# A change to a kernel

A Trainium2 kernel in raw Bass. Each change is traced through the code before it is run; then its result is given, and at the end why.

## The inputs

From the reference program:

~~~python
D_MODEL = 4096
BATCH = 1
SEQ = 256
DEPTH = 1
MLA_HEADS = 16
Q_LORA_RANK = 1024
KV_LORA_RANK = 512
QK_NOPE_DIM = 128
QK_ROPE_DIM = 64
QK_HEAD_DIM = QK_NOPE_DIM + QK_ROPE_DIM
V_HEAD_DIM = 128
MLA_WIDTH = MLA_HEADS * V_HEAD_DIM
ROPE_THETA = 10000.0
Q_BLOCK = 128
DIL_GROUPS = ((128, 1), (512, 4), (2048, 16))
N_DIL_GROUPS = 3
DSWA_HEADS_PER_GROUP = 8
DSWA_HEADS = N_DIL_GROUPS * DSWA_HEADS_PER_GROUP
DSWA_HEAD_DIM = 128
DSWA_QKV_WIDTH = DSWA_HEADS * DSWA_HEAD_DIM
DSWA_WIDTH = DSWA_HEADS_PER_GROUP * DSWA_HEAD_DIM
REL_BUCKETS = 32
REL_MAX_DISTANCE = 1024
DEEPNORM_ALPHA = (2.0 * DEPTH) ** 0.25
DEEPNORM_BETA = (8.0 * DEPTH) ** -0.25
LN_EPS = 1e-5
RMS_EPS = 1e-6
NEG_INF = -1e30
IN_SPLITS = (
    Q_LORA_RANK,
    KV_LORA_RANK + QK_ROPE_DIM,
    DSWA_QKV_WIDTH,
    DSWA_QKV_WIDTH,
    DSWA_QKV_WIDTH,
    MLA_WIDTH,
    DSWA_WIDTH,
    D_MODEL,
    D_MODEL,
)
IN_WIDTH = sum(IN_SPLITS)
DSWA_V_START = IN_OFFSETS[3]
~~~

The reference program's inputs, by name, type and shape:

~~~text
x: float32 [1, 256, 4096]
emb_ln_g: float32 [4096]
emb_ln_b: float32 [4096]
rel_bias: float32 [32, 24]
w_in: float32 [1, 4096, 22080]
q_a_norm_g: float32 [1, 1024]
w_q_b: float32 [1, 1024, 3072]
kv_a_norm_g: float32 [1, 512]
w_kv_b: float32 [1, 512, 4096]
w_o_mla: float32 [1, 2048, 4096]
w_o_dswa: float32 [1, 1024, 4096]
w_out: float32 [1, 4096, 4096]
ln_g: float32 [1, 4096]
ln_b: float32 [1, 4096]
~~~

## The kernel

This version passes the check below. Parts that the changes do not touch are left out, as marked.

~~~python
import numpy as np
from contextlib import ExitStack, contextmanager
import concourse.bass as bass
from concourse import mybir
F32 = mybir.dt.float32
F32R = mybir.dt.float32r
ALU = mybir.AluOpType
ACT = mybir.ActivationFunctionType
AX = mybir.AxisListType
P = 128
D = 4096
SEQ = 256
TT = SEQ // P
Q_RANK, KV_RANK = 1024, 512
MLA_HEADS, NOPE, ROPE, HD = 16, 128, 64, 128
# ... lines 16 to 19 left out
DS_W = GH * HD
QKV_W = NG * DS_W
# ... lines 22 to 27 left out
COL_DQ = COL_KVA + KV_RANK + ROPE
COL_DK = COL_DQ + QKV_W
COL_DV = COL_DK + QKV_W
COL_GM = COL_DV + QKV_W
COL_GD = COL_GM + MLA_W
COL_RM = COL_GD + DS_W
COL_RD = COL_RM + D
# ... lines 35 to 38 left out
CW = 512
RING = 4
XPARTS = D // CW
AHEAD = 3
Z_CUTS = (0, 2, 4, 8, 16, 24, 32)
WARM = 3
# ... lines 45 to 55 stand in the diff
def is_seven(g):
    return g % QUADS in SEVEN
def sevens_before(g):
# ... lines 59 to 64 stand in the diff
def rope_table():
    inv = np.float32(1.0) / (np.float32(10000.0) ** (np.arange(0, ROPE, 2, dtype=np.float32) / np.float32(ROPE)))
# ... lines 67 to 84 left out
class Chunk:
    def __init__(self, w, col, per, left, slots, kt, width, side):
        self.w, self.col, self.per, self.left = w, col, per, left
        self.slots, self.kt, self.width, self.side = slots, kt, width, side
class Section:
    def __init__(self, name, turns, chunks):
        self.name, self.turns, self.chunks = name, turns, chunks
        self.per_slot, self.per_chunk = sum(c.slots for c in chunks), len(chunks)
def sections():
    def full(col, per, side, w="in"):
        return Chunk(w, col, per, "h", KT // 2, 2, CW, side)
    def unit(u, per, side):
        return [Chunk("qb", UNIT_Q * u, per * UNIT_Q, "qa", 4, 2, UNIT_Q, side),
                Chunk("kvb", CW * u, per * CW, "kva", 4, 1, CW, side + "_kv")]
# ... lines 99 to 105 left out
    body.append(full(COL_DQ + CW, COL_RM - (COL_DQ + CW), "mix"))
    out = [
        Section("start", None,
                [full(COL_QA, 0, "hT")]
# ... lines 110 to 117 stand in the diff
        Section("dswa", 2, body),
        Section("merge0", None, [
            Chunk("om", 0, 0, "am", 8, 2, CW, "rm"),
            Chunk("od", 0, 0, "b", 4, 2, CW, "ym")]),
        Section("merge", 6, [
# ... lines 123 to 130 stand in the diff
        Section("out7", None, [full(7 * CW, 0, "fin6", "out")]),
    ]
    slot = chunk = 0
    for s in out:
        s.slot0, s.chunk0 = slot, chunk
# ... lines 136 to 140 left out
SECTIONS, NSLOTS, NCHUNKS = sections()
SEC = {s.name: s for s in SECTIONS}
def at(i, per, base):
    return base if i is None else i * per + base
# ... lines 145 to 149 left out
        with nc.Fori(0, section.turns, engines=(engine.engine,), hint_back_edge=True) as i:
# ... lines 151 to 153 left out
    for ci, c in enumerate(section.chunks):
# ... lines 155 to 159 left out
        self.engine, self.sem, self.n, self.i, self.per = engine, sem, 0, None, 0
# ... lines 161 to 185 left out
def program(nc, x, emb_g, emb_b, rel_bias, w_in, qa_g, w_qb, kva_g, w_kvb, w_om, w_od, w_out, ln_g, ln_b, out):
# ... lines 187 to 190 left out
    blocks_d = nc.dram_tensor("pair_blocks", (2 * PAIRS, P, TT, CW), F32).ap()
    bias_rows_d = nc.dram_tensor("bias_rows", (NG * GH, PITCH), F32).ap()
    with ExitStack() as ctx:
        K = 1024
        base = (nc.sbuf_base + 31) // 32 * 32
        OPER = base
        RINGS = OPER + 64 * K
        R_A = RINGS + 48 * K
        R_B = R_A + 32 * K
        R_C = R_B + 16 * K
        SMALL = R_C + 32 * K
        def sb(name, at_, shape, dt=F32):
            return nc.alloc_sbuf_tensor_at(name, shape, dt, offset=at_).ap()
        oper_hi = sb("oper_hi", OPER, [P, KT, SEQ], F32R)
        oper_lo = sb("oper_lo", OPER + 32 * K, [P, KT, SEQ], F32R)
# ... lines 206 to 219 left out
        q_raw = [sb(f"q_raw{n}", at_, [P, 4, CW]) for n, at_ in enumerate((R_B, R_B + 8 * K, RINGS + 32 * K, RINGS + 40 * K))]
        q_low = [sb(f"q_low{n}", at_, [P, 4, CW], F32R) for n, at_ in enumerate((R_B, R_B + 8 * K, RINGS + 32 * K, RINGS + 40 * K))]
        q_hi = [sb(f"q_hi{n}", at_, [P, 7, CW], F32R) for n, at_ in enumerate((R_C, RINGS, RINGS + 14 * K))]
        q_sum = [sb(f"q_sum{n}", R_C + 32 * K + 3328 + n * 6 * K, [P, 3, CW]) for n in range(2)]
        q_sum_low = [sb(f"q_sum_low{n}", R_C + 32 * K + 3328 + n * 6 * K, [P, 3, CW], F32R) for n in range(2)]
        c_first = sb("c_first", R_A + 28 * K, [P, 2, CW])
        c_sb = [c_first[:, 0, :], c_first[:, 1, :], sb("c_third", R_C + 14 * K, [P, CW]), sb("c_fourth", RINGS + 28 * K, [P, CW])]
# ... lines 227 to 229 left out
        b_lo = sb("b_lo", R_B + 8 * K, [P, GH, SEQ], F32R)
# ... lines 231 to 236 stand in the diff
        q_sb = sb("q_sb", R_C + 24 * K, [P, TT, 2, QHD])
        v_sb = sb("v_sb", R_C + 27 * K, [P, TT, 2, HD])
        qn_hi = sb("qn_hi", R_C + 29 * K, [P, 2, SEQ], F32R)
        a_sb = sb("a_sb", R_C, [P, TT, CW])
        dv_sb = sb("dv_sb", R_C + 4 * K, [P, TT, CW])
        dqT = sb("dqT", R_C + 8 * K, [P, QUAD, SEQ])
        dkT = sb("dkT", R_C + 12 * K, [P, QUAD, SEQ])
# ... lines 244 to 250 stand in the diff
        ident = sb("ident", o, [P, P])
# ... lines 252 to 262 left out
        TAIL = o + 3328
# ... lines 264 to 283 left out
        sig_m = sb("sig_m", TAIL, [P, TT, CW])
        sig_d = sb("sig_d", TAIL + 4 * K, [P, TT, CW])
# ... lines 286 to 291 left out
        acc = [ctx.enter_context(nc.psum_tensor(f"acc{n}", [P, TT, CW], F32)) for n in range(2)]
        BK = [ctx.enter_context(nc.psum_tensor(f"bank{n}", [P, CW], F32)) for n in range(4)]
        bA, bB, bC, bD = BK
        def sem(name):
            return ctx.enter_context(nc.semaphore(name))
        w_loaded = [sem(f"w_loaded{n}") for n in range(RING)]
        w_hi_ready, w_lo_ready, slot_done, acc_free = (sem(n) for n in ("w_hi_ready", "w_lo_ready", "slot_done", "acc_free"))
        x_loaded = [sem(f"x_loaded{n}") for n in range(XPARTS)]
        consts_loaded, bias_in = sem("consts_loaded"), sem("bias_in")
        vector_step, pool_step, sqrt_ready, var_ready = (sem(n) for n in ("vector_step", "pool_step", "sqrt_ready", "var_ready"))
        gains_ps, gains_ready = sem("gains_ps"), sem("gains_ready")
        z_ready, hT_ps, hT_hi, hT_val, hT_lo = (sem(n) for n in ("z_ready", "hT_ps", "hT_hi", "hT_val", "hT_lo"))
# ... lines 304 to 310 stand in the diff
                             "qk_lo_ready", "scores", "negmax", "probs_ready", "probsT_ps", "probsT0", "probsT1", "o_ps",
                             "gated_ready", "gT_ps", "am_hi_ready", "am_lo_ready"))
        (dT_ps, dTA_ready, dTB_ready, dscores, dnegmax, dprobs_ready, dprobsT_ps, dprobsT_ready, do_ps, do_ready,
         mdiff_ready, mexp_ready, mix_ready, bT_ps, b_hi_ready, b_lo_ready) = (
            sem(n) for n in ("dT_ps", "dTA_ready", "dTB_ready", "dscores", "dnegmax", "dprobs_ready", "dprobsT_ps",
                             "dprobsT_ready", "do_ps", "do_ready", "mdiff_ready", "mexp_ready", "mix_ready", "bT_ps",
# ... lines 317 to 325 stand in the diff
        (t_step, t_made, t_hi_ready, t_lo_ready, sum_step, sums_ready, q_hi_ready, q_lo_ready, quad_done, p1_out, u_done, c_done,
         c_gated, blocks_stored, fourth_stored, raw_free, sig_m_loaded, sig_d_loaded) = (
            sem(n) for n in ("t_step", "t_made", "t_hi_ready", "t_lo_ready", "sum_step", "sums_ready", "q_hi_ready", "q_lo_ready",
                             "quad_done", "p1_out", "u_done", "c_done", "c_gated", "blocks_stored", "fourth_stored", "raw_free",
                             "sig_m_loaded", "sig_d_loaded"))
        emb_loaded, x_again, ln_g_loaded = ([sem(f"{name}{n}") for n in range(2)] for name in ("emb_loaded", "x_again", "ln_g_loaded"))
# ... lines 332 to 353 left out
        def chunk_index(section, i, ci):
            return at(i, section.per_chunk, section.chunk0 + ci)
        def wait_slot_done(engine, section, i, n):
            engine.wait_ge(slot_done, at(i, section.per_slot, section.slot0 + n + 1))
# ... lines 358 to 363 stand in the diff
                return [c for c, ci, j, m in slots_of(s) if m == n][0]
# ... lines 365 to 370 left out
        def _(sp):
            for n in range(XPARTS):
                cols = slice(n * D // XPARTS, (n + 1) * D // XPARTS)
                sp.dma_start(x_sb[:, :, cols], x_rows[:, :, cols]).then_inc(x_loaded[n], 16)
            sp.wait_ge(x_loaded[XPARTS - 4], 16)
            def quad_loads():
                for g in range(NQ):
                    p, q = g // QUADS, g % QUADS
                    if g == 0:
                        sp.wait_ge(rows_stored, 16)
                    elif g in (2, 3):
                        sp.wait_ge(slot_done, SEC["start"].per_slot - (2 if g == 2 else 0))
                    elif g >= RAWS and is_seven(g - RAWS):
# ... lines 384 to 392 stand in the diff
                    quad_loads()
                with turns(nc, sp, s) as i:
                    first = [c.col if i is None else sp.snap(i * c.per + c.col) for c in s.chunks]
                    bare = [m for c, _, j, m in slots_of(s) if i is not None and j == 0 and c.col == 0]
                    for c, ci, j, n in slots_of(s):
                        if n not in bare:
                            wait_before_rewrite(sp, w_lo_ready, s, i, n + 1 if n + 1 in bare else n)
                        if s.name == "gates" and n == 3:
                            sp.wait_ge(quad_done, NQ - 1)
                        rows = weights[c.w][j * c.kt * P:(j + 1) * c.kt * P]
# ... lines 403 to 409 left out
        def _(pe):
            def product(s, i, c, ci, j, n):
# ... lines 412 to 414 left out
                hi, lo = left[c.left]
# ... lines 416 to 426 left out
                ins.then_inc(slot_done, 1)
            def three(y, hi, lo, wh, wl, start, stop):
                pe.matmul(y, hi, wh, start=start, stop=False)
                pe.matmul(y, hi, wl, start=False, stop=False)
                return pe.matmul(y, lo, wh, start=False, stop=stop)
            def direct_quad(p, q):
                g = p * QUADS + q
                raw_lo, hi = q_low[g % RAWS], q_hi[g % HIS]
                banks = direct_banks(p)
                pe.wait_ge(q_lo_ready, splits_before(g + 1))
                for i in range(2):
                    for t in range(TT):
# ... lines 439 to 443 left out
                        for a in range(2):
                            k = 2 * q + a
                            ins = three(banks[2 * i + t], oper_hi[:, k, tok(t)], oper_lo[:, k, tok(t)], hi[:, 2 * a + i, :],
                                        raw_lo[:, 2 * a + i, :], q == 0 and a == 0, q == QUADS - 1 and a == 1)
                ins.then_inc(quad_done, 1)
            def seven_quad(p, q):
                g, n = p * QUADS + q, SEVEN.index(q)
                raw_lo, hi = q_low[g % RAWS], q_hi[g % HIS]
                sum_lo = q_sum_low[sevens_before(g) % 2]
                first, last = n == 0, n == len(SEVEN) - 1
                p2, p3, p4, x = direct_banks(p)
                p1, p6, p7, p5 = mixed_banks(p)
                if p == 0 and first:
                    pe.wait_ge(acc_free, 4)
# ... lines 458 to 465 left out
                three(p4, t_hi[:, n, 3, :], t_lo[:, n, 3, :], hi[:, 3, :], raw_lo[:, 3, :], False, False).then_inc(raw_free, 1)
# ... lines 467 to 633 left out
            def side(s, i, c, ci, j):
# ... lines 635 to 648 left out
                elif c.side == "qa1":
                    if j == 6:
                        pe.wait_ge(normed, 2)
# ... lines 652 to 658 stand in the diff
                    unit = i if i is not None else MLA_HEADS // 2 - (1 if c.side == "mla_last" else 2)
                    mla_side(step, unit + 1, unit * 2 + 1, unit * 2 + SEC["mla"].chunk0)
                elif c.side[:3] == "att":
                    att(int(c.side[3]), i, j, chunk_index(s, i, ci))
                elif c.side == "mix" and j in (8, 9):
                    if j == 8:
                        pe.wait_ge(mix_ready, at(i, 1, 1))
                    for hh in range(2):
                        for t in range(TT):
                            ins = pe.transpose(BK[j - 8][:, hh * SEQ + t * P:hh * SEQ + (t + 1) * P],
                                               o_sb[:, 0, t, 2 * (j - 8) + hh, :], ident)
# ... lines 670 to 676 stand in the diff
                            ins = pe.transpose(BK[j - 2][:, hh * SEQ + t * P:hh * SEQ + (t + 1) * P],
                                               ym[:, t, f * P:(f + 1) * P], ident)
                    ins.then_inc(mT_ps, 1)
# ... lines 680 to 730 left out
        def _(act):
# ... lines 732 to 744 left out
            def hT_pair(b):
                act.wait_ge(hT_ps, b + 1)
                for a in range(2):
# ... lines 748 to 750 left out
                    act.activation(h_val[:, k % 4, :], BK[b % 4][:, a * SEQ:(a + 1) * SEQ], ACT.Identity,
                                   scale=gains[:, k:k + 1], bias=gains[:, KT + k:KT + k + 1]).then_inc(hT_val, 1)
# ... lines 753 to 757 left out
                                   accum_out=stat[:, 4 + t:5 + t]).then_inc(sumsq_ready, 1)
            def t_high(n):
                act.wait_ge(t_made, n + 1)
                act.activation(t_hi[:, n, :, :], t_val[:, :, :], ACT.Copy).then_inc(t_hi_ready, 1)
            def quad_high(g):
                r, h = g % RAWS, g % HIS
                if g >= HIS:
                    act.wait_ge(quad_done, g - HIS + 1)
                elif g == 1:
                    act.wait_ge(w_lo_ready, SEC["start"].per_slot)
                elif g == 2:
                    act.wait_ge(slot_done, SEC["start"].per_slot - 1)
# ... lines 770 to 776 stand in the diff
            def first_product_out(p):
                act.wait_ge(quad_done, p * QUADS + QUADS - 1)
                if p:
                    act.wait_ge(fourth_stored, 16 * p)
# ... lines 781 to 787 stand in the diff
                for g in range(NQ):
                    p, q = g // QUADS, g % QUADS
# ... lines 790 to 796 stand in the diff
                for n in range(AHEAD):
                    split_hi(SEC["gates"], None, SEC["gates"].chunks[0], n)
                gate_pair(PAIRS - 1)
# ... lines 800 to 851 left out
            def side(s, i, c, ci, j, n):
# ... lines 853 to 861 left out
                elif c.side == "kva1":
# ... lines 863 to 869 left out
                    if j == 8:
                        act.wait_ge(kpe_ps, 1)
                        act.activation(kpeT[0:ROPE, :], bC[0:ROPE, 0:SEQ], ACT.Copy).then_inc(kpe_hi_ready, 1)
                elif c.side == "qa1":
                    if j == 1:
                        act.wait_ge(acc_free, 4)
                        sums_of_squares(qa_sb, Q_RANK, 1)
                    if j == 3:
# ... lines 878 to 890 stand in the diff
                    heads = bass.ds(unit * 2, 2) if i is not None else slice(2 * unit, 2 * unit + 2)
                    mla_side(step, unit + 1, unit * 2 + 1, am_hi[:, heads, :])
                elif c.side[:3] == "att":
                    att(int(c.side[3]), i, j)
                elif c.side == "mix":
                    if j == 0:
                        wait_slot_done(act, s, i, n - 1)
                        act.activation(gate_sb[:, :, :], acc[(s.chunk0 + ci - 1) % 2][:, :, :], ACT.Sigmoid).then_inc(gate_sig, 1)
                    if j == 1:
                        act.wait_ge(mdiff_ready, at(i, 1, 1))
                        act.activation(wgt[:, :, :], wgt[:, :, :], ACT.Exp).then_inc(mexp_ready, 1)
                    if j in (8, 9):
# ... lines 903 to 926 stand in the diff
                    act.activation(ln_rows_sb[:, cols], ln_raw[:, cols], ACT.Copy).then_inc(ln_hi, 1)
            act.wait_ge(gains_ps, 1)
            act.activation(gains[:, :], bD[:, 0:NV], ACT.Copy).then_inc(gains_ready, 1)
# ... lines 930 to 960 left out
        def _(dve):
# ... lines 962 to 998 left out
            def t_values(n):
# ... lines 1000 to 1008 left out
                dve.tensor_tensor(t1, b11, b12, ALU.subtract).then_inc(t_step, 1)
# ... lines 1010 to 1013 left out
                dve.tensor_tensor(t4, b21, t2, ALU.subtract).then_inc(t_made, 1)
                dve.sem_inc(t_step, 1)
            def t_low(n):
                dve.wait_ge(t_hi_ready, n + 1)
                dve.tensor_tensor(t_lo[:, n, :, :], t_val[:, :, :], t_hi[:, n, :, :].bitcast(F32), ALU.subtract).then_inc(t_lo_ready, 1)
# ... lines 1019 to 1025 stand in the diff
                a21 = raw[:, 1:2, :].broadcast_to([P, 2, CW])
                dve.tensor_tensor(out_[:, 0:2, :], a21, raw[:, 3::-3, :], ALU.add).then_inc(sum_step, 1)
                dve.wait_ge(sum_step, 2 * m + 1)
                dve.tensor_tensor(out_[:, 2, :], out_[:, 0, :], raw[:, 0, :], ALU.add).then_inc(sum_step, 1)
                dve.wait_ge(sum_step, 2 * m + 2)
                dve.tensor_tensor(raw[:, 1, :], out_[:, 2, :], raw[:, 2, :], ALU.add).then_inc(sums_ready, 1)
            def quad_low(g):
                r, h = g % RAWS, g % HIS
                dve.wait_ge(q_hi_ready, splits_before(g) + 1)
                dve.tensor_tensor(q_low[r], q_raw[r], q_hi[h][:, 0:4, :].bitcast(F32), ALU.subtract).then_inc(q_lo_ready, 1)
                if is_seven(g):
                    m = sevens_before(g) % 2
                    dve.wait_ge(q_hi_ready, splits_before(g) + 2)
                    dve.tensor_tensor(q_sum_low[m], q_sum[m], q_hi[h][:, 4:7, :].bitcast(F32), ALU.subtract).then_inc(q_lo_ready, 1)
            def mixed_out(p):
# ... lines 1041 to 1043 left out
                dve.tensor_tensor(c1, c0, p6, ALU.subtract).then_inc(u_done, 1)
# ... lines 1045 to 1096 left out
            def silu(dst, src, sigmoids):
                dve.wait_ge(gate_sig, sigmoids)
                dve.tensor_tensor(dst, dst, src, ALU.mult).then_inc(acc_free, 1)
            def mla_side(step, unit1, head1, gate, am_h, am_l):
# ... lines 1101 to 1130 left out
                elif step == 7:
                    dve.wait_ge(am_hi_ready, unit1)
                    dve.tensor_tensor(am_l, bA[:, :].rearrange("p (a b) -> p a b", a=2), am_h.bitcast(F32),
# ... lines 1134 to 1147 stand in the diff
                ins.then_inc(acc_free, 1)
            def att(g, s, i, j):
                kw = SEQ if g == 0 else P
                if j == 2:
                    for n, (dst, bank) in enumerate(((dkT, bB), (dqT, bD))):
                        dve.wait_ge(dT_ps, at(i, 4 * NG, 4 * g + 2 * n + 2))
                        dve.tensor_copy(dst[:, 2:4, :], bank[:, :].rearrange("p (a b) -> p a b", a=2)).then_inc(dTB_ready, 1)
# ... lines 1155 to 1180 left out
            def side(s, i, c, ci, j, n):
                prev = acc[(s.chunk0 + ci - 1) % 2]
# ... lines 1183 to 1196 left out
                elif c.side == "kva1":
# ... lines 1198 to 1204 left out
                    if j == 8:
                        dve.wait_ge(kpe_hi_ready, 1)
                        dve.tensor_tensor(kpeT[ROPE:P, :], bC[0:ROPE, 0:SEQ], kpeT[0:ROPE, :].bitcast(F32),
                                          ALU.subtract).then_inc(kpe_lo_ready, 1)
                elif c.side == "qa0":
                    if j == 0:
                        evacuate(s, i, n, [(qa_sb[:, :, 0:CW], prev[:, :, :])])
                    if j == 2:
                        half = (ROWLEN + 1) // 2
                        dve.wait_ge(rows_ps, 1)
                        dve.tensor_copy(rowsb[:, half:ROWLEN], bB[0:NG * GH, 0:ROWLEN - half]).then_inc(rows_ready2, 1)
                elif c.side == "qa1":
                    if j in (3, 4, 5):
                        scale_latent(qa_sb, Q_RANK, 2, j - 3)
                    if 6 <= j < 10:
# ... lines 1220 to 1229 stand in the diff
                    if j == 0 and c.side != "mla_kv":
                        evacuate_kv(s, i, n)
                    unit = i if i is not None else MLA_HEADS // 2 - (1 if c.side == "mla_last" else 2)
# ... lines 1233 to 1239 left out
                elif c.side[:3] == "att":
                    if j == 0:
                        evacuate(s, i, n, [(a_sb, prev[:, :, :])])
# ... lines 1243 to 1259 stand in the diff
                        dve.wait_ge(sig_m_loaded, at(i, 16, 16 if i is not None else 16 * GATE_PAIRS))
                    dve.tensor_tensor(ym, prev[:, :, :], sig_m, ALU.mult).then_inc(acc_free, 1)
# ... lines 1262 to 1280 stand in the diff
                    rows_again(i, int(c.side[3]) + 1, (j - 8) // 2)
                elif c.side[:3] == "fin" and j == 3:
                    residual(s, i, n - j, int(c.side[3]), prev)
# ... lines 1284 to 1421 left out
            def last_root(t):
# ... lines 1423 to 1438 left out
                hi, lo = (shift_cols[:, t, :].rearrange("p (u v) -> p u v", u=2)[:, :, n] for n in range(2))
# ... lines 1440 to 1461 left out
        def _(pool):
# ... lines 1463 to 1477 left out
            def load_bias(quad, head):
# ... lines 1479 to 1484 left out
                for t in range(TT if g == 0 else 1):
                    n = TT if g == 0 else 1
                    dst = bias_sb[:, b, t * SEQ:t * SEQ + n * P].rearrange("p (u k) -> p u k", u=n)
                    off = ROWLEN - 1 - ((n - t) * NDL + 2 * (LEN - 1))
                    src = bass.AP(tensor=bias_rows_d.tensor, offset=first + off, ap=[[1, P], [NDL, n], [1, P]])
                    pool.dma_start(dst, src).then_inc(bias_loaded[b], 16)
# ... lines 1491 to 1495 left out
            rotate(kva_sb[:, :, KV_RANK:KV_RANK + ROPE], ropet, kpe_roped, None)
# ... lines 1497 to 1507 stand in the diff
                def one(i):
                    pool.wait_ge(acc_free, at(i, 2, chunks0))
# ... lines 1510 to 1512 left out
                else:
                    with pool.Fori(0, turns_) as i:
                        steps.enter(i, POOL_STEPS["mla"])
# ... lines 1516 to 1523 stand in the diff
                    load_bias(quad, g * QUAD + h)
                    if h == 1:
                        if u:
                            pool.wait_ge(do_ps, QUAD * u)
                        pool.dma_start(dv_sb[:, :, :], blocks_d[V_BLOCK + 2 * g + quad]).then_inc(dv_loaded, 16)
                    if h == 1 and g == 0:
                        if quad:
                            pool.wait_ge(mix_ready, quad)
                        pool.dma_start(dk_sb[:, :, :], blocks_d[K_BLOCK + quad]).then_inc(dk_loaded, 16)
                    if h == 2 and g + 1 < NG:
# ... lines 1534 to 1543 stand in the diff
            pool.wait_ge(m_lo, KT // 2 - 2)
            pool.wait_ge(merged, D // CW)
            pool.wait_ge(mT_ps, D // (2 * P))
            pool.memset(ln_raw[:, :], 0.0).then_inc(ln_zeroed, 1)
            for n in range(D // CW):
                cols = slice(n * CW, (n + 1) * CW)
                pool.wait_ge(slot_done, first + (KT // 2) * n)
                if n >= 2:
                    pool.wait_ge(h_done, n - 1)
# ... lines 1553 to 1579 left out
~~~

## The check

Each version is built for the chip and then run in the instruction-level simulator with its race detector on. The run must end, and the outputs must be finite and agree with the reference within bounds. A version can fail by a data race, a semaphore race, a deadlock, NaN or inf, wrong values, a read of memory that it has not written, or a refusal by the build. The simulator fills memory that was never written with NaN and refuses most reads of bytes that still belong to an earlier tile. The race detector takes semaphore waits and drains, with what follows from them, as order. Queue order serves between TensorE's matmuls and transposes, except in the row-tile case below; on another engine it does not order a compute instruction's write after an earlier compute instruction's read, whatever the distance. It also counts as data races, when nothing orders them, two engines on one PSUM bank and 32-partition quadrant, reads included; two matmuls from different row tiles of one tiling mode into one bank and quadrant; and two Pool instructions in which different Q7 cores both read or both write the same 16 partitions, the cores being counted from each operand's start partition. A wait on an engine's compute instruction covers its earlier compute instructions. Most reads of SBUF or PSUM bytes last written under another tensor's name are refused, padding included.

## Change 1, to the kernel above

~~~diff
--- before.py
+++ after.py
@@ -45,11 +45,14 @@
 KT = D // P
 QUAD = CW // HD
 UNIT_Q = 2 * QHD
-KV_PAIRS, GATE_PAIRS = 6, 7
-PAIRS = KV_PAIRS + GATE_PAIRS
+KV_PAIRS, OTHER_PAIRS, GATE_PAIRS = 6, 2, 7
+PAIRS = KV_PAIRS + OTHER_PAIRS + GATE_PAIRS
 QUADS = KT // 2
-PAIR_COLS = [COL_DK + 2 * CW * n for n in range(KV_PAIRS)] + [COL_RM + CW + 2 * CW * n for n in range(GATE_PAIRS)]
-K_BLOCK, V_BLOCK, RM_BLOCK, RD_BLOCK = 0, KV_PAIRS, 2 * KV_PAIRS, 2 * KV_PAIRS + GATE_PAIRS
+BLOCK_COLS = [COL_DK + CW * n for n in range(2 * KV_PAIRS)] + [COL_GM + CW, COL_GM + 2 * CW, COL_GM + 3 * CW, COL_RD + 7 * CW] \
+    + [COL_RM + CW + CW * n for n in range(2 * GATE_PAIRS)]
+K_BLOCK, V_BLOCK, GM_BLOCK = 0, KV_PAIRS, 2 * KV_PAIRS
+RM_BLOCK = GM_BLOCK + 2 * OTHER_PAIRS
+RD_BLOCKS = [RM_BLOCK + GATE_PAIRS + n for n in range(GATE_PAIRS)] + [GM_BLOCK + 3]
 SEVEN = tuple(range(2, QUADS - 1, 2))
 NQ = PAIRS * QUADS
 RAWS, HIS = 4, 3
@@ -59,6 +62,17 @@
     return sum(is_seven(n) for n in range(g))
 def splits_before(g):
     return g + sevens_before(g)
+def pair_loads(p):
+    return [(0, 2, BLOCK_COLS[2 * p])] if BLOCK_COLS[2 * p + 1] == BLOCK_COLS[2 * p] + CW else \
+        [(i, 1, BLOCK_COLS[2 * p + i]) for i in range(2)]
+def quad_arrivals(g):
+    return 16 * sum(len(pair_loads(n // QUADS)) for n in range(g % RAWS, g + 1, RAWS))
+def gated_pieces(p):
+    if p < KV_PAIRS + OTHER_PAIRS - 1:
+        return ()
+    return (1, 2) if p == KV_PAIRS + OTHER_PAIRS - 1 else (1, 2, 4)
+def gated_before(p):
+    return sum(len(gated_pieces(n)) for n in range(p))
 def positions():
     t, p = np.meshgrid(np.arange(TT), np.arange(P), indexing="ij")
     return TT * p + t
@@ -110,8 +124,8 @@
                 + [Chunk("in", COL_KVA + half * n, 0, "h", KT // 2, 2, half, s) for n, s in ((0, "qa0"), (1, "kva0"))]
                 + [full(COL_QA + CW, 0, "kva1")]),
         Section("gates", None,
-                [full(COL_GM, 0, "qa1")] + [full(COL_GM + CW * n, 0, f"gm{n - 1}") for n in (1, 2, 3)]),
-        Section("unit0", None, unit(0, 0, "gm3")),
+                [full(COL_GM, 0, "qa1")]),
+        Section("unit0", None, unit(0, 0, "gm0")),
         Section("mla", 6, unit(1, 1, "mla")),
         Section("mla7", None, unit(7, 0, "mla")),
         Section("dq0", None, [full(COL_DQ, 0, "mla_last")]),
@@ -123,8 +137,7 @@
             Chunk("om", CW, CW, "am", 8, 2, CW, "yd"),
             Chunk("od", CW, CW, "b", 4, 2, CW, "ym")]),
         Section("merge7", None, [
-            full(COL_RD + 7 * CW, 0, "yd6"),
-            Chunk("om", 7 * CW, 0, "am", 8, 2, CW, "rd_split"),
+            Chunk("om", 7 * CW, 0, "am", 8, 2, CW, "yd6"),
             Chunk("od", 7 * CW, 0, "b", 4, 2, CW, "ym")]),
         Section("out0", None, [full(0, 0, "yd_last", "out")]),
         Section("out", 3, [full(CW, 2 * CW, "fin0", "out"), full(2 * CW, 2 * CW, "fin1", "out")]),
@@ -231,6 +244,7 @@
         ln_g_row = sb("ln_g_row", R_B, [P, D])
         h_val = sb("h_val", R_C, [P, 4, SEQ])
         gm_sb = sb("gm_sb", R_C, [P, TT, MLA_W])
+        gm_sig = sb("gm_sig", R_A, [P, 3, TT, CW])
         kva_hi = sb("kva_hi", R_C + 16 * K, [P, KV_RANK // P, SEQ], F32R)
         kva_lo = sb("kva_lo", R_C + 20 * K, [P, KV_RANK // P, SEQ], F32R)
         qa_sb = sb("qa_sb", R_C + 24 * K, [P, TT, Q_RANK])
@@ -244,7 +258,6 @@
         o_sb = sb("o_sb", R_C + 16 * K, [P, NG, TT, QUAD, HD])
         gate_sb = sb("gate_sb", R_C + 28 * K, [P, TT, CW])
         dk_sb = sb("dk_sb", R_C + 28 * K, [P, TT, CW])
-        mT = sb("mT", R_C, [P, KT, SEQ])
         ln_raw = sb("ln_raw", R_C, [ROWS, D])
         ln_rows_sb = sb("ln_rows_sb", R_C + 16 * K, [ROWS, D], F32R)
         o = SMALL
@@ -304,7 +317,7 @@
         rows_ps, rows_ready, rows_ready2, rows_stored = (sem(n) for n in ("rows_ps", "rows_ready", "rows_ready2", "rows_stored"))
         sumsq_ready, normed, nT_ps, nT_hi, nT_val, nT_lo = (sem(n) for n in ("sumsq_ready", "normed", "nT_ps", "nT_hi", "nT_val", "nT_lo"))
         kpe_roped, kpe_ps, kpe_hi_ready, kpe_lo_ready = (sem(n) for n in ("kpe_roped", "kpe_ps", "kpe_hi_ready", "kpe_lo_ready"))
-        gate_sig = sem("gate_sig")
+        gate_sig, gm_loaded, gm_gated = sem("gate_sig"), sem("gm_loaded"), sem("gm_gated")
         (q_evac, q_roped, qnT_ps, qpT_ps, knT_ps, qn_hi_ready, qp_hi_ready, kn_hi_ready, qk_lo_ready, scores, negmax, probs_ready,
          probsT_ps, probsT0, probsT1, o_ps, gated_ready, gT_ps, am_hi_ready, am_lo_ready) = (
             sem(n) for n in ("q_evac", "q_roped", "qnT_ps", "qpT_ps", "knT_ps", "qn_hi_ready", "qp_hi_ready", "kn_hi_ready",
@@ -317,9 +330,9 @@
                              "b_hi_ready", "b_lo_ready"))
         dk_loaded, dv_loaded = sem("dk_loaded"), sem("dv_loaded")
         bias_loaded = [sem(f"bias_loaded{n}") for n in range(2)]
-        (r_sig, merged, mT_ps, mTA_ready, mTB_ready, m_hi, m_lo, h_done, ln_zeroed, ln_raw_loaded, ln_hi, ln_lo,
+        (r_sig, merged, mT_ps, m_hi, m_lo, h_done, ln_zeroed, ln_raw_loaded, ln_hi, ln_lo,
          last_ps, last_taken, shift_ready, shift_ps, shift_rows_ready, offsets_ps, y_done, stored) = (
-            sem(n) for n in ("r_sig", "merged", "mT_ps", "mTA_ready", "mTB_ready", "m_hi", "m_lo", "h_done",
+            sem(n) for n in ("r_sig", "merged", "mT_ps", "m_hi", "m_lo", "h_done",
                              "ln_zeroed", "ln_raw_loaded", "ln_hi", "ln_lo", "last_ps", "last_taken", "shift_ready", "shift_ps",
                              "shift_rows_ready", "offsets_ps", "y_done", "stored"))
         q_loaded = [sem(f"q_loaded{n}") for n in range(RAWS)]
@@ -358,6 +371,10 @@
         def wait_before_rewrite(engine, semaphore, section, i, n):
             if i is not None or section.slot0 + n >= RING:
                 engine.wait_ge(semaphore, at(i, section.per_slot, section.slot0 + n - RING + 1))
+        def merge_block(i, c):
+            return 0 if i is not None else {"yd6": 6, "yd_last": 7}[c.side]
+        def merged_tiles(i, c, j):
+            return bass.ds(i * 4 + 2 * (j - 2), 2) if i is not None else slice(4 * merge_block(i, c) + 2 * (j - 2), 4 * merge_block(i, c) + 2 * (j - 1))
         def chunk_ahead(si, n):
             s = SECTIONS[si]
             if n < s.per_slot:
@@ -384,9 +401,10 @@
                         sp.wait_ge(raw_free, sevens_before(g - RAWS) + 1)
                     elif g >= RAWS:
                         sp.wait_ge(quad_done, g - RAWS + 1)
-                    rows = w_in[0][2 * q * P:(2 * q + 2) * P, PAIR_COLS[p]:PAIR_COLS[p] + 2 * CW]
-                    sp.dma_start(q_raw[g % RAWS].rearrange("p (a i) n -> p a (i n)", a=2),
-                                 rows.rearrange("(a p) n -> p a n", p=P)).then_inc(q_loaded[g % RAWS], 16)
+                    for i, n, col in pair_loads(p):
+                        rows = w_in[0][2 * q * P:(2 * q + 2) * P, col:col + n * CW]
+                        sp.dma_start(q_raw[g % RAWS].rearrange("p (a i) n -> p a (i n)", a=2)[:, :, i * CW:(i + n) * CW],
+                                     rows.rearrange("(a p) n -> p a n", p=P)).then_inc(q_loaded[g % RAWS], 16)
                 sp.wait_ge(quad_done, NQ - 2)
             for s in SECTIONS:
                 if s.name == "gates":
@@ -652,7 +670,7 @@
                         pe.wait_ge(c_done, 4 * PAIRS)
                     if 6 <= j < 10:
                         norm_pair(qa_sb, j - 6, j - 4)
-                elif c.side == "gm3" and j == 0:
+                elif c.side == "gm0" and j == 0:
                     pe.wait_ge(kpe_lo_ready, 1)
                 elif c.side in ("mla", "mla_kv", "mla_last"):
                     step = j + 4 if c.side == "mla_kv" else j
@@ -670,7 +688,7 @@
                     ins.then_inc(bT_ps, 1)
                 elif c.side in ("yd", "yd6", "yd_last") and j in (2, 3):
                     if j == 2:
-                        pe.wait_ge(merged, at(i, 1, 1 if i is not None else 7 if c.side == "yd6" else 8))
+                        pe.wait_ge(merged, at(i, 1, merge_block(i, c) + 1))
                     for hh in range(2):
                         for t in range(TT):
                             f = 2 * (j - 2) + hh
@@ -770,7 +788,7 @@
                 if is_seven(g):
                     act.wait_ge(sums_ready, sevens_before(g) + 1)
                 else:
-                    act.wait_ge(q_loaded[r], 16 * (g // RAWS + 1))
+                    act.wait_ge(q_loaded[r], quad_arrivals(g))
                 act.activation(q_hi[h][:, 0:4, :], q_raw[r][:, :, :], ACT.Copy).then_inc(q_hi_ready, 1)
                 if is_seven(g):
                     act.activation(q_hi[h][:, 4:7, :], q_sum[sevens_before(g) % 2][:, :, :], ACT.Copy).then_inc(q_hi_ready, 1)
@@ -781,7 +799,8 @@
                     act.wait_ge(blocks_stored, 32 * p)
                 act.activation(c_sb[0], mixed_banks(p)[0], ACT.Copy).then_inc(p1_out, 1)
             def gate_pair(p):
-                for n, c in ((1, c_sb[3]), (2, c_sb[2]), (4, c_first[:, :, :])):
+                for n in gated_pieces(p):
+                    c = {1: c_sb[3], 2: c_sb[2], 4: c_first[:, :, :]}[n]
                     act.wait_ge(c_done, 4 * p + n)
                     act.activation(c, c, ACT.Sigmoid).then_inc(c_gated, 1)
             def column_pairs():
@@ -790,7 +809,7 @@
                     if p and q == 1:
                         first_product_out(p - 1)
                     quad_high(g)
-                    if p > KV_PAIRS and q == 2:
+                    if p and q == 2:
                         gate_pair(p - 1)
                 first_product_out(PAIRS - 1)
                 act.wait_ge(quad_done, NQ - 1)
@@ -878,13 +897,13 @@
                         root(3)
                     if 6 <= j < 10:
                         norm_val(2 * KT, j - 6, j - 4)
-                elif c.side[:2] == "gm" and j == 0 and c.side != "gm3_kv":
+                    if j in (10, 12, 14):
+                        k = (j - 10) // 2
+                        act.wait_ge(gm_loaded, 48)
+                        act.activation(gm_sig[:, k, :, :], gm_sb[:, :, (k + 1) * CW:(k + 2) * CW], ACT.Sigmoid).then_inc(gate_sig, 1)
+                elif c.side == "gm0" and j == 0:
                     wait_slot_done(act, s, i, n - 1)
-                    k = int(c.side[2])
-                    if k == 0:
-                        act.wait_ge(blocks_stored, 32 * PAIRS)
-                    act.activation(gm_sb[:, :, k * CW:(k + 1) * CW], acc[(s.chunk0 + ci - 1) % 2][:, :, :],
-                                   ACT.Sigmoid).then_inc(gate_sig, 1)
+                    act.activation(gm_sb[:, :, 0:CW], acc[(s.chunk0 + ci - 1) % 2][:, :, :], ACT.Sigmoid).then_inc(gate_sig, 1)
                 elif c.side in ("mla", "mla_kv", "mla_last"):
                     step = j + 4 if c.side == "mla_kv" else j
                     unit = i if i is not None else MLA_HEADS // 2 - (1 if c.side == "mla_last" else 2)
@@ -903,24 +922,13 @@
                         act.wait_ge(bT_ps, at(i, 2, j - 7))
                         act.activation(b_hi[:, bass.ds(i * QUAD + 2 * (j - 8), 2), :], BK[j - 8][:, :].rearrange("p (a b) -> p a b", a=2),
                                        ACT.Copy).then_inc(b_hi_ready, 1)
-                elif c.side in ("rm", "rd_split") and j == 0:
+                elif c.side == "rm" and j == 0:
                     wait_slot_done(act, s, i, n - 1)
-                    act.activation(sig_m if c.side == "rm" else sig_d, acc[(s.chunk0 + ci - 1) % 2][:, :, :],
-                                   ACT.Sigmoid).then_inc(r_sig, 1)
-                elif c.side == "rd_split" and 1 <= j:
-                    if j == 1:
-                        act.wait_ge(slot_done, s.slot0 + KT // 2)
-                        act.wait_ge(mTB_ready, 7)
-                    for b in (2 * (j - 1), 2 * (j - 1) + 1):
-                        act.activation(oper_hi[:, 2 * b:2 * b + 2, :], mT[:, 2 * b:2 * b + 2, :], ACT.Copy).then_inc(m_hi, 1)
-                elif c.side in ("yd", "yd6") and j == 2:
-                    act.wait_ge(mT_ps, at(i, 2, 1 if i is not None else 13))
-                    act.activation(mT[:, bass.ds(i * 4, 2) if i is not None else slice(24, 26), :], bA[:, :].rearrange("p (a b) -> p a b", a=2), ACT.Copy).then_inc(mTA_ready, 1)
-                elif c.side == "yd_last":
-                    if j in (2, 3):
-                        act.wait_ge(mT_ps, 14 + j - 1)
-                        k = 28 + 2 * (j - 2)
-                        act.activation(oper_hi[:, k:k + 2, :], BK[j - 2][:, :].rearrange("p (a b) -> p a b", a=2), ACT.Copy).then_inc(m_hi, 1)
+                    act.activation(sig_m, acc[(s.chunk0 + ci - 1) % 2][:, :, :], ACT.Sigmoid).then_inc(r_sig, 1)
+                elif c.side in ("yd", "yd6", "yd_last") and j in (2, 3):
+                    act.wait_ge(mT_ps, at(i, 2, 2 * merge_block(i, c) + j - 1))
+                    act.activation(oper_hi[:, merged_tiles(i, c, j), :], BK[j - 2][:, :].rearrange("p (a b) -> p a b", a=2),
+                                   ACT.Copy).then_inc(m_hi, 1)
                 elif c.side == "fin6" and j in (6, 8, 10, 12):
                     cols = slice((j - 6) // 2 * D // 4, ((j - 6) // 2 + 1) * D // 4)
                     act.wait_ge(ln_raw_loaded, 64)
@@ -1019,7 +1027,7 @@
             def quad_sums(g):
                 r, m = g % RAWS, sevens_before(g)
                 raw, out_ = q_raw[r], q_sum[m % 2]
-                dve.wait_ge(q_loaded[r], 16 * (g // RAWS + 1))
+                dve.wait_ge(q_loaded[r], quad_arrivals(g))
                 if m >= 2:
                     before = [n for n in range(g) if is_seven(n)][-2]
                     dve.wait_ge(quad_done, before + 1)
@@ -1134,14 +1142,14 @@
                                       ALU.subtract).then_inc(am_lo_ready, 1)
             def evacuate_q(s, i, n):
                 wait_slot_done(dve, s, i, n - 1)
-                a = acc[0][:, :, 0:UNIT_Q].rearrange("p t (h d) -> p t h d", h=2)
+                a = acc[SEC["unit0"].chunk0 % 2][:, :, 0:UNIT_Q].rearrange("p t (h d) -> p t h d", h=2)
                 unit1 = at(i, 1, {"unit0": 1, "mla": 2, "mla7": 8}[s.name])
                 for t in range(TT):
                     ins = dve.tensor_copy(q_sb[:, t], a[:, t])
                 ins.then_inc(acc_free, 1)
             def evacuate_kv(s, i, n):
                 wait_slot_done(dve, s, i, n - 1)
-                a = acc[1][:, :, :].rearrange("p t (h x d) -> p t h x d", h=2, x=2)
+                a = acc[(SEC["unit0"].chunk0 + 1) % 2][:, :, :].rearrange("p t (h x d) -> p t h x d", h=2, x=2)
                 for t in range(TT):
                     dve.tensor_copy(k_sb[:, t], a[:, t, :, 0])
                     ins = dve.tensor_copy(v_sb[:, t], a[:, t, :, 1])
@@ -1220,10 +1228,16 @@
                         if j == 6:
                             dve.wait_ge(rows_stored, 16)
                         norm_split(qa_hi, qa_lo, j - 6, j - 4)
-                elif c.side in ("gm0", "gm1", "gm2", "gm3") and j == 0:
-                    k = int(c.side[2])
-                    silu(gm_sb[:, :, k * CW:(k + 1) * CW], prev[:, :, :], k + 1)
-                elif c.side == "gm3_kv" and j == 0:
+                    if j in (11, 13, 15):
+                        k = (j - 11) // 2
+                        dst = gm_sb[:, :, (k + 1) * CW:(k + 2) * CW]
+                        dve.wait_ge(gate_sig, k + 1)
+                        dve.tensor_tensor(dst, dst, gm_sig[:, k, :, :], ALU.mult).then_inc(gm_gated, 1)
+                elif c.side == "gm0" and j == 0:
+                    silu(gm_sb[:, :, 0:CW], prev[:, :, :], 4)
+                elif c.side == "gm0" and j == 1:
+                    dve.wait_ge(gm_gated, 3)
+                elif c.side == "gm0_kv" and j == 0:
                     evacuate_q(s, i, n)
                 elif c.side in ("mla", "mla_kv", "mla_last"):
                     step = j + 4 if c.side == "mla_kv" else j
@@ -1243,17 +1257,9 @@
                     att(int(c.side[3]), s, i, j)
                 elif c.side == "mix":
                     merge_groups(s, i, j, prev)
-                elif c.side in ("rm", "rd_split"):
-                    if j == 0:
-                        dve.wait_ge(r_sig, 1 if c.side == "rm" else 2)
-                        dve.sem_inc(acc_free, 1)
-                    elif c.side == "rd_split":
-                        if j == 1:
-                            dve.wait_ge(slot_done, s.slot0 + KT // 2)
-                        for b in (2 * (j - 1), 2 * (j - 1) + 1):
-                            dve.wait_ge(m_hi, b + 1)
-                            dve.tensor_tensor(oper_lo[:, 2 * b:2 * b + 2, :], mT[:, 2 * b:2 * b + 2, :],
-                                              oper_hi[:, 2 * b:2 * b + 2, :].bitcast(F32), ALU.subtract).then_inc(m_lo, 1)
+                elif c.side == "rm" and j == 0:
+                    dve.wait_ge(r_sig, 1)
+                    dve.sem_inc(acc_free, 1)
                 elif c.side == "ym" and j == 0:
                     wait_slot_done(dve, s, i, n - 1)
                     if s.name != "merge0":
@@ -1262,19 +1268,15 @@
                 elif c.side in ("yd", "yd6", "yd_last"):
                     if j == 0:
                         wait_slot_done(dve, s, i, n - 1)
-                        if c.side != "yd_last":
-                            dve.wait_ge(sig_d_loaded, at(i, 16, 16 if i is not None else 16 * GATE_PAIRS))
+                        dve.wait_ge(sig_d_loaded, at(i, 16, 16 * (merge_block(i, c) + 1)))
                         dve.tensor_tensor(sig_d, prev[:, :, :], sig_d, ALU.mult).then_inc(acc_free, 1)
                         dve.wait_ge(acc_free, free1)
                         dve.tensor_tensor(ym, ym, sig_d, ALU.add).then_inc(merged, 1)
-                    if c.side in ("yd", "yd6") and j == 3:
-                        dve.wait_ge(mT_ps, at(i, 2, 2 if i is not None else 14))
-                        dve.tensor_copy(mT[:, bass.ds(i * 4 + 2, 2) if i is not None else slice(26, 28), :], bB[:, :].rearrange("p (a b) -> p a b", a=2)).then_inc(mTB_ready, 1)
-                    if c.side == "yd_last" and j in (2, 3):
-                        k = 28 + 2 * (j - 2)
-                        dve.wait_ge(m_hi, 13 + j)
-                        dve.tensor_tensor(oper_lo[:, k:k + 2, :], BK[j - 2][:, :].rearrange("p (a b) -> p a b", a=2),
-                                          oper_hi[:, k:k + 2, :].bitcast(F32), ALU.subtract).then_inc(m_lo, 1)
+                    if j in (2, 3):
+                        k = merged_tiles(i, c, j)
+                        dve.wait_ge(m_hi, at(i, 2, 2 * merge_block(i, c) + j - 1))
+                        dve.tensor_tensor(oper_lo[:, k, :], BK[j - 2][:, :].rearrange("p (a b) -> p a b", a=2),
+                                          oper_hi[:, k, :].bitcast(F32), ALU.subtract).then_inc(m_lo, 1)
                     if c.side == "yd_last" and j in (8, 10):
                         rows_again(None, 0, (j - 8) // 2)
                 elif c.side[:3] == "fin" and j in (8, 10):
@@ -1497,11 +1499,16 @@
             for p in range(PAIRS):
                 dst = blocks_d[2 * p:2 * p + 2].rearrange("i p t n -> p i t n")
                 for n, (piece, c) in enumerate(((dst[:, 1, 1, :], c_sb[3]), (dst[:, 1, 0, :], c_sb[2]), (dst[:, 0, :, :], c_first[:, :, :]))):
-                    if p < KV_PAIRS:
+                    if (1, 2, 4)[n] in gated_pieces(p):
+                        pool.wait_ge(c_gated, gated_before(p) + n + 1)
+                    else:
                         pool.wait_ge(c_done, 4 * p + (1, 2, 4)[n])
-                    else:
-                        pool.wait_ge(c_gated, 3 * (p - KV_PAIRS) + n + 1)
                     pool.dma_start(piece, c).then_inc(blocks_stored if n else fourth_stored, 16)
+            pool.wait_ge(fourth_stored, 16 * PAIRS)
+            pool.wait_ge(blocks_stored, 32 * PAIRS)
+            pool.wait_ge(quad_done, NQ)
+            for k in range(3):
+                pool.dma_start(gm_sb[:, :, (k + 1) * CW:(k + 2) * CW], blocks_d[GM_BLOCK + k]).then_inc(gm_loaded, 16)
             pool.wait_ge(rows_stored, 16)
             shape = [P, TT, 2, ROPE]
             for n, (turns_, chunks0) in enumerate(((None, SEC["unit0"].chunk0 + 1), (6, SEC["mla"].chunk0 + 1), (None, SEC["mla7"].chunk0 + 1))):
@@ -1516,8 +1523,6 @@
                         one(i)
                     steps.leave(turns_)
             pool.wait_ge(am_lo_ready, MLA_HEADS // 2)
-            pool.wait_ge(fourth_stored, 16 * PAIRS)
-            pool.wait_ge(blocks_stored, 32 * PAIRS)
             units = [(quad, g) for quad in range(GH // QUAD) for g in range(NG)]
             for u, (quad, g) in enumerate(units):
                 for h in range(QUAD):
@@ -1534,10 +1539,12 @@
                         pool.wait_ge(dT_ps, 4 * u + 2)
                         pool.dma_start(dk_sb[:, :, :], blocks_d[K_BLOCK + 2 * (g + 1) + quad]).then_inc(dk_loaded, 16)
             pool.wait_ge(mix_ready, GH // QUAD)
-            for n in range(GATE_PAIRS):
+            for n in range(D // CW):
                 if n:
                     pool.wait_ge(merged, n)
-                pool.dma_start(sig_d[:, :, :], blocks_d[RD_BLOCK + n]).then_inc(sig_d_loaded, 16)
+                pool.dma_start(sig_d[:, :, :], blocks_d[RD_BLOCKS[n]]).then_inc(sig_d_loaded, 16)
+                if n == GATE_PAIRS:
+                    break
                 pool.wait_ge(acc_free, SEC["merge0"].chunk0 + 2 * n + 1)
                 pool.dma_start(sig_m[:, :, :], blocks_d[RM_BLOCK + n]).then_inc(sig_m_loaded, 16)
             first = SEC["out0"].slot0
~~~

### Trace

1. Hunks in order.
 - Constants: pairs go from 13 to 15, with `BLOCK_COLS`, `GM_BLOCK`, `RM_BLOCK` and `RD_BLOCKS`.
 - Helpers: `pair_loads`, `quad_arrivals`, `gated_pieces`, `gated_before`.
 - Sections: `gates` keeps one chunk; `unit0` gets side `gm0`; `merge7` loses its RD chunk.
 - Memory and semaphores: `gm_sig` at R_A, `mT` gone; `gm_loaded` and `gm_gated` in, `mTA_ready` and `mTB_ready` out.
 - SP: one or two loads per quad on `q_loaded[r]`.
 - PE: sides `gm0` and `yd*`, `merged` waits.
 - ACT: gating of column pairs, three sigmoids into `gm_sig`, `m_hi` straight into `oper_hi`.
 - DVE: `quad_arrivals`, `evacuate_q`/`evacuate_kv` parity, `gm_sb` products, `m_lo` from banks.
 - Pool: stores, three `gm_sb` loads, eight `sig_d` loads.

2. Block indices. `BLOCK_COLS` has 12 K/V entries, then GM+1, GM+2, GM+3 and RD+7 at 12 to 15, then 14 entries from `COL_RM + CW`. `COL_RD = COL_RM + D` is eight CW on, so 16 to 22 are RM 1 to 7 and 23 to 29 are RD 0 to 6. `RM_BLOCK` = 16 and `RD_BLOCKS` = 23..29 then 15. All agree. The DRAM tensor has 30 blocks.

3. Loads. Pair 7 is (GM+3, RD+7), not adjacent, so two loads of `[P, 2, 512]` fill `i*CW:(i+1)*CW` of the rearranged view. Does a wait accept half a quad? `quad_arrivals(111)` = 16·28 = 448 and `quad_arrivals(115)` = 480, the sum of both loads. Slot r is reloaded only after `quad_done` or `raw_free` of quad g−4, so the increments of quad g+4 cannot fill quad g's count. The skill's DMA page warns of exactly that sharing; here only the two pieces of one quad share, and the wait wants both in full. Closed. Pair 8 continues at 448+4·32+16 = 592.

4. Gating. `gated_pieces(7)` = (1, 2): c_sb[3] and c_sb[2], the i=1 half, block 15 (RD+7). c_first, block 14 (GM+3), stays raw. Pool waits `c_gated` 1 and 2 for pair 7, then `c_done` 32 for c_first. `gated_before(8)` = 2, so 3, 4, 5. The last is 2+3·7 = 23, and ACT makes 23 increments. ACT runs `gate_pair(p-1)` at q == 2 after `first_product_out(p-1)`, and the last after it as well. Counts agree.

5. Chunk parity. `start` has 4 chunks, so `gates.chunk0` = 4 and `unit0.chunk0` = 5 (was 8). The qb chunks are 5, 7, …, 19, all acc[1]; the kvb chunks 6, 8, … are acc[0]. `acc[SEC["unit0"].chunk0 % 2]` = acc[1] and the other acc[0]. `gm0` takes `acc[(5+0-1)%2]` = acc[0], the GM chunk 4. `acc_free` reaches 5 with `silu`, 6 with `evacuate_q`, and Pool waits `unit0.chunk0 + 1` = 6. Slots fall by 48 and later 16 more, multiples of RING. PAIRS stays odd, so a parity in the left-out `direct_banks` ends as before.

6. `gm_sb` loads. `gm_sb` is 16 KiB at R_C: it covers `q_hi[0]` (0 to 14 KiB) and c_third (14 to 16 KiB). Is anything still reading them? Pool waits `fourth_stored` 240, `blocks_stored` 480 and `quad_done` NQ = 240 first. The last covers PE's reads of `q_hi[0]`, and through `q_lo_ready` DVE's; the stores cover c_third and the DRAM source blocks. Chunk 0 is written by ACT in `gm0`, after PE's last slot of `gates`, and touches no c_third byte (0–2 and 8–10 KiB). The removed `blocks_stored` wait is replaced by `gm_loaded` 48, reached only after Pool's wait, so later writes over c_first stay ordered too.

7. `gm_sig`: 12 KiB at R_A, below c_first at R_A+28K. Who else lives there? Declarations of `t_hi`, `t_lo`, `qa_hi`, `am_hi` are left out. ACT writes after `gm_loaded`, hence after all quads, so any column-pair operand there is dead. The danger is `qa_hi`/`qa_lo`, written at j 6 to 9 and used afterwards. DVE's `rows_stored` wait at j == 6 matches SP's `rows_stored` wait before loading `q_raw[0]` at R_B, which points to R_B; the lines do not prove it. Nothing printed puts a conflict at R_A. Later writers there come after gm0 j 1, where DVE waits `gm_gated` 3.

8. `gm_sb` gating counts: ACT raises `gate_sig` 1 to 3 at j 10, 12, 14; DVE waits k+1 at j 11, 13, 15, which carries `gm_loaded`. `gm0` adds the fourth, and `silu` waits 4. The total is four as before, so later `gate_sig` counts hold. DVE waits `gm_gated` 3 before the MLA gates read the products.

9. Writing `oper_hi` during merge. `mT` existed because RD+7 still needed h. Now the last "h" chunk is RM 0, in the second `dswa` turn. ACT writes `merged_tiles` after `mT_ps`, an increment PE makes after that chunk; DVE writes `oper_lo` after `m_hi`. The merge chunks read am and b. No live h is overwritten.

10. Merge counts. i=0: merged 1, `mT_ps` 1 and 2, tiles 0–1 and 2–3. i=5: `merged` 6, `mT_ps` 11 and 12, tiles 20–23. yd6: 7, 13 and 14, tiles 24–27. yd_last: 8, 15 and 16, tiles 28–31. `m_hi` and `m_lo` total 16, in the old tile order, so Pool's 14 still comes.

11. PSUM banks. DVE reads BK[0] after ACT's `m_hi`, while ACT takes BK[1] and PE writes BK[1] before `mT_ps`: no pair on one bank at once. Does PE's next transpose into BK[0] race DVE's read? PE waits `merged` of the next block, raised by DVE after both subtracts. The skill's PSUM page counts any two engines on one bank and quadrant, and each handover here has a semaphore. Rewriting `ym` comes after DVE waited `m_hi` 2b+2, which covers both transposes.

12. `sig_d` loads: load n waits `merged` n, raised by the add that reads `sig_d`. Load 7 waits 7, from yd6, and yd_last waits 128. `sig_m` still has seven loads, on `acc_free` chunk0+1 up to +13. No cycle: `merged` 7 needs only load 6. Pool reaches the GM loads without anything ACT makes later, so `gm_loaded` closes no cycle either.

13. Leftovers: `ln_raw` at R_C is cleared after `mT_ps` 16 and `merged` 8, with no `mT` there any more. New operands are fp32 in SBUF or plain DMA; `oper_hi` written by ACT as F32R is as in the former yd_last. Two semaphores replace two.

14. Forecast: no fault is found in the printed lines. The riskiest new access is `gm_sig` on R_A together with the load into `gm_sb`; `pool.wait_ge(quad_done, NQ)` with the two store waits closes the printed part, leaving the hidden R_A placement as residual risk. A pass is expected.

Verdict before the run: it passes the check (chance of passing: 83 in 100).

### Result

The version failed with a data race.

~~~text
RaceCondition: Single-core race (core 0)
WRITE(w_raw_51) without proper synchronization with prior op READ(q_hi1_74) which is DVE instruction #969, but this WRITE is only synchronized with DVE instructions through #968. The current op is SDMA packets on HWDGE queue of SP (qSPDynamicHW) engines 0,1,2,3,4,5,6,7,8,9,10,11,12,13,14,15 (#328 on engine 0).
Prior Instruction I-17028 : DVE TensorTensor wait:S[q_hi_ready]>=343 out=[dt.float32r@q_low2_71_set:[[2048, 128], [1, 2048]]] in=[dt.float32@q_raw2_67_set:[[2048, 128], [1, 2048]], dt.float32@q_hi1_74_set:[[3584, 128], [1, 2048]]] op=AluOpType.subtract  update:S[q_lo_ready]++1
Current Instruction I-778 :  SP DMACopy wait:S[w_lo_ready]>=61 out=[dt.float32@w_raw_51_set:[[4096, 128], [512, 2], [1, 512]]] in=[dt.float32@in_w_in_set+10816:[[22080, 128], [2826240, 2], [1, 512]]] queue=qSPDynamicHW mode=Copy oob_is_err=True cce_op=AluOpType.bypass single_packet=False ant_dge_precooked=True  update:S[w_loaded0]+=16
Prior Instruction Traceback:
  File
~~~

## Trying a fix

SP's write of `w_raw`, the GM chunk at column 10816 = `COL_GM`, lacks order after DVE #969, which reads `q_hi1`. Its `q_hi_ready` 343 is `splits_before(238) + 1`, so it is quad 238. `PAIRS = KV_PAIRS + OTHER_PAIRS + GATE_PAIRS` moved NQ from 208 to 240. With `HIS` 3 the last users of `q_hi[1]` and `q_hi[2]` were quads 205 and 206; now they are 238 and 239. SP's wait for NQ - 2 = 238 covers only through quad 237. `q_hi[1]` lies at RINGS, likely under the raw ring. SP needs NQ - 1 before slot 0. Slot 3 and ACT's first `split_hi` calls likely overlie `q_hi[2]` and need NQ. `quad_done` covers PE and, through `q_lo_ready`, DVE. The traceback is cut.

~~~diff
--- before.py
+++ after.py
@@ -406,5 +406,5 @@
                         sp.dma_start(q_raw[g % RAWS].rearrange("p (a i) n -> p a (i n)", a=2)[:, :, i * CW:(i + n) * CW],
                                      rows.rearrange("(a p) n -> p a n", p=P)).then_inc(q_loaded[g % RAWS], 16)
-                sp.wait_ge(quad_done, NQ - 2)
+                sp.wait_ge(quad_done, NQ - 1)
             for s in SECTIONS:
                 if s.name == "gates":
@@ -417,5 +417,5 @@
                             wait_before_rewrite(sp, w_lo_ready, s, i, n + 1 if n + 1 in bare else n)
                         if s.name == "gates" and n == 3:
-                            sp.wait_ge(quad_done, NQ - 1)
+                            sp.wait_ge(quad_done, NQ)
                         rows = weights[c.w][j * c.kt * P:(j + 1) * c.kt * P]
                         cols = rows[:, bass.ds(first[ci], c.width)]
@@ -813,5 +813,5 @@
                         gate_pair(p - 1)
                 first_product_out(PAIRS - 1)
-                act.wait_ge(quad_done, NQ - 1)
+                act.wait_ge(quad_done, NQ)
                 for n in range(AHEAD):
                     split_hi(SEC["gates"], None, SEC["gates"].chunks[0], n)
~~~

Counts 239 and 240 now cover the last quads in `q_hi[1]` and `q_hi[2]`, so the three handovers match the new residue modulo `HIS`. The last residues modulo `RAWS` are unchanged. Every quad is loaded and split before the raised waits, and the final direct quad should need nothing that ACT makes after them, so a deadlock is unlikely. The remaining risk is a second fault hidden at R_A or in a left-out wait. A pass is expected. Chance of passing: 79 in 100.

The patched version passed the check.

The run confirms that the raised waits clear the reported race without a deadlock; the patched version was not run on a chip. The patch cures the fault and keeps the whole change. Slot 0 now waits for the quad before the last, slot 3 and ACT's first splits for the last one. The overlap of `q_hi[2]` rests on left-out declarations, a guess that the try marks as likely, and no run tested the second or third edit alone.

## Why change 1 failed

The rule is the checker's, named in the message: an overwrite must be ordered after the earlier read, here by a wait or by what follows from one. Before the change the same lines were safe only because NQ % HIS was 1, which put the final quad in buffer 0, at R_C; at 240 the remainder is 0, the final quad is in buffer 2, and quad 238, the one in the message, is in buffer 1. A chip is exposed too (not run): the code has no wait there, so the DMA can overwrite operands DVE and PE still use.

The trace in hindsight. No step visited SP's `sp.wait_ge(quad_done, NQ - 2)` or the `n == 3` wait on `NQ - 1`, although NQ changes in the first hunk. Step 5 checked that "PAIRS stays odd" for bank parity but did not take NQ modulo HIS. Step 6 looked at `q_hi[0]` alone and left buffers 1 and 2, at `RINGS` and `RINGS + 14 * K`, unexamined. It was thus assumed that the tail waits, tuned to 208 quads, still named the right buffers at 240.

The printed declaration of `q_hi`, the index `g % HIS` and SP's wait were enough to raise the question. The declaration of `w_raw` is left out, so its overlap with buffer 1 could be confirmed only by the message.

The counts in steps 2 to 4, 10 and 12 hold on recounting. The pass that step 14 expected did not follow, since the tail handover had not been traced; the fault lay in printed waits, not in the hidden R_A placement that it named as the residual risk. Its claim that Pool's `quad_done` and store waits close the printed part holds only for the access it named, `gm_sig` with the load into `gm_sb`: they order Pool's loads, not SP's load into the ring.

To carry over. When a change alters the trip count of a rotating buffer, recompute which physical buffer each of the last trips uses, and compare it with every hand-over wait written as the total minus a constant.
